# A change to a kernel

A Trainium2 kernel in raw Bass. Each change is traced through the code before it is run; then its result is given, and at the end why.

## The inputs

From the reference program:

~~~python
D_MODEL = 2048
BATCH = 1
SEQ = 256
DEPTH = 1
GRID_W = 64
CTX_LEN = 256
D_FF = 5632
N_MOD = 9
EPS = 1e-6
HG_WIDTH = D_MODEL // 2
HG_HEADS = 8
HG_DK = HG_WIDTH // HG_HEADS
HG_DV = HG_WIDTH // HG_HEADS
CHUNK = 64
HY_WIDTH = D_MODEL - HG_WIDTH
FILT_EMB = 33
FILT_ORDER = 64
DECAY_TARGET = 1e-2
DECAY_FAST_PCT = 0.3
DECAY_SLOW_PCT = 1.5
COL_Q = 3 * HG_WIDTH
COL_G = 4 * HG_WIDTH
COL_HY = 5 * HG_WIDTH
IN_COLS = 5 * HG_WIDTH + 3 * HY_WIDTH
kernel_name = 'hybrid_hgrn2_hyena_macaron_dit'
F32 = jnp.float32
_drawn_inputs = setup_inputs
def setup_inputs(seed: int = 0) -> dict:
    key = jax.random.key(seed)
    ks = iter(jax.random.split(key, 40))
    def nrm(shape, scale):
        return jax.random.normal(next(ks), shape, F32) * scale
    def gain(shape):
        return 1.0 + nrm(shape, 0.02)
    return {
        'x': nrm((BATCH, SEQ, D_MODEL), 1.0),
        'c': nrm((BATCH, D_MODEL), 1.0),
        'ctx': nrm((BATCH, CTX_LEN, D_MODEL), 1.0),
        'c_ctx': nrm((D_MODEL,), 1.0),
        'ada_w': nrm((DEPTH, D_MODEL, N_MOD * D_MODEL), D_MODEL ** -0.5),
        'ada_b': nrm((DEPTH, N_MOD * D_MODEL), 0.02),
        'norm_ffn1': gain((DEPTH, D_MODEL)),
        'ffn1_w1': nrm((DEPTH, D_MODEL, D_FF), D_MODEL ** -0.5),
        'ffn1_w3': nrm((DEPTH, D_MODEL, D_FF), D_MODEL ** -0.5),
        'ffn1_w2': nrm((DEPTH, D_FF, D_MODEL), D_FF ** -0.5),
        'norm_mix': gain((DEPTH, D_MODEL)),
        'w_in': nrm((DEPTH, D_MODEL, IN_COLS), D_MODEL ** -0.5),
        'hg_lb_logits': nrm((2, DEPTH + 1, HG_WIDTH), 0.5),
        'hg_norm': gain((DEPTH, HG_WIDTH)),
        'hy_conv_w': nrm((DEPTH, 3, 3 * HY_WIDTH), 3 ** -0.5),
        'hy_conv_b': nrm((DEPTH, 3 * HY_WIDTH), 0.02),
        'filt_w1': nrm((DEPTH, FILT_EMB, FILT_ORDER), FILT_EMB ** -0.5),
        'filt_b1': nrm((DEPTH, FILT_ORDER), 0.1),
        'filt_w2': nrm((DEPTH, FILT_ORDER, FILT_ORDER), FILT_ORDER ** -0.5),
        'filt_b2': nrm((DEPTH, FILT_ORDER), 0.1),
        'filt_w3': nrm((DEPTH, FILT_ORDER, FILT_ORDER), FILT_ORDER ** -0.5),
        'filt_b3': nrm((DEPTH, FILT_ORDER), 0.1),
        'filt_freq': 1.0 + nrm((DEPTH, FILT_ORDER), 0.1),
        'filt_w_out': nrm((DEPTH, FILT_ORDER, 4 * HY_WIDTH), FILT_ORDER ** -0.5),
        'hy_d': nrm((DEPTH, 2, HY_WIDTH), 0.1),
        'w_out': nrm((DEPTH, D_MODEL, D_MODEL), D_MODEL ** -0.5),
        'norm_ffn2': gain((DEPTH, D_MODEL)),
        'ffn2_w1': nrm((DEPTH, D_MODEL, D_FF), D_MODEL ** -0.5),
        'ffn2_w3': nrm((DEPTH, D_MODEL, D_FF), D_MODEL ** -0.5),
        'ffn2_w2': nrm((DEPTH, D_FF, D_MODEL), D_FF ** -0.5),
        'final_norm': gain((D_MODEL,)),
    }
def setup_inputs(seed=0):
    import zlib
    import numpy as np
    out = dict(_drawn_inputs(seed))
    spreads = {}
    factors = {'ctx': 3.244,
     'norm_ffn1': 5.679,
     'norm_mix': 4.281,
     'hg_norm': 22.471,
     'hy_conv_b': 64.0,
     'filt_b1': 4.866,
     'filt_b2': 3.637,
     'filt_b3': 4.102,
     'filt_freq': 8.0,
     'norm_ffn2': 22.208,
     'final_norm': 7.88}
    for name, (base, spread) in spreads.items():
        noise = np.random.default_rng([zlib.crc32(name.encode()), seed]).standard_normal(out[name].shape)
        drawn = base * np.exp(spread * noise) if base else spread * noise
        out[name] = __import__('jax').numpy.asarray(drawn.astype(out[name].dtype))
    for name, factor in factors.items():
        out[name] = (out[name] * factor).astype(out[name].dtype)
    return out
~~~

## The kernel

This version passes the check below. Parts that the changes do not touch are left out, as marked.

~~~python
from contextlib import ExitStack
import numpy as np
import concourse.bass as bass
from concourse import mybir
F32 = mybir.dt.float32
F32R = mybir.dt.float32r
I32 = mybir.dt.int32
ACT = mybir.ActivationFunctionType
ALU = mybir.AluOpType
P = 128
D = 2048
KB = D // P
SEQ = 256
CTX = 256
TB = SEQ // P
# ... lines 16 to 21 left out
HEADS = 8
# ... lines 23 to 25 left out
HY = D - HG
GRID_W = 64
FILT_EMB = 33
FILT_ORDER = 64
LEVELS = 8
UNIT = 1024
RING = 4
KG = KB // 4
TWO_PI = 2.0 * np.pi
# ... lines 35 to 48 left out
WIDE = 8
PLAIN = range(ADA_UNITS)
# ... lines 51 to 59 stand in the diff
    n2 = 2 * SEQ
    t = np.arange(SEQ, dtype=np.float64)
# ... lines 62 to 70 stand in the diff
    pos = np.arange(SEQ, dtype=np.float32)
    tt = pos / np.float32(SEQ - 1)
# ... lines 73 to 81 stand in the diff
    masks = np.concatenate(masks, 1).astype(np.int32)
    return {
        "t_dft": np.ascontiguousarray(dft),
        "t_fold": np.ascontiguousarray(fold),
        "t_emb": np.ascontiguousarray(z),
        "t_window": np.ascontiguousarray(window),
        "t_mask": np.ascontiguousarray(masks),
        "t_ident": np.eye(P, dtype=np.float32),
# ... lines 90 to 100 left out
def build(nc, i, out):
    with ExitStack() as life:
        def sem(name):
            return life.enter_context(nc.semaphore(name))
        def sb(name, shape, dt=F32, scope=life):
            return scope.enter_context(nc.sbuf_tensor(name, shape, dt))
# ... lines 107 to 127 left out
        tok_sq, tok_sum, tok_root, tok_rstd = (pairs4[:, c0:c0 + n] for c0, n in ((8, 8), (16, 4), (20, 4), (24, 4)))
# ... lines 129 to 143 left out
        ffn1 = ExitStack()
        y_res = sb("y_res", [P, KB, CTX], scope=ffn1)
# ... lines 146 to 161 stand in the diff
        yin = sb("yin", [P, TB, D], scope=tok_in)
        tok_in.close()
        taps = sb("taps", [P, TB, 2, 512], scope=first)
        tabs = sb("tabs", [P, TB, 2, 512], scope=first)
        tsum = sb("tsum", [P, TB, 512], scope=first)
        tdif = sb("tdif", [P, TB, 512], scope=first)
        spec_out = sb("spec_out", [P, 4, 512], scope=first)
        ada_even = [states[:, 2 * t:2 * t + 2].rearrange("p a n c -> p (a n c)") for t in range(2)]
        ada_wide = ada_raw + raw
        first.close()
        ffn = ExitStack()
        h1_hi = sb("h1_hi", [P, 2, KB, SEQ], F32R, scope=ffn)
        h1_lo = sb("h1_lo", [P, 2, KB, SEQ], F32R, scope=ffn)
# ... lines 175 to 254 left out
        bank = [life.enter_context(nc.psum_tensor(f"bank{n}", [P, 512], F32)) for n in range(8)]
        gate_dram = nc.dram_tensor("gate_row_spill", [KB, P], F32, kind="Internal").ap()
        spec_dram = nc.dram_tensor("spec_spill", [2, P, 4, HY], F32, kind="Internal").ap()
# ... lines 258 to 272 left out
        mlp_in = sem("mlp_in")
        x_in = sem("x_in")
        y_in = sem("y_in")
# ... lines 276 to 284 left out
        fm_pe = sem("fm_pe")
        fm_sin = sem("fm_sin")
        fm_dve = sem("fm_dve")
        fs_in = sem("fs_in")
# ... lines 289 to 291 left out
        fs_l1 = sem("fs_l1")
        fs_asum = sem("fs_asum")
# ... lines 294 to 299 stand in the diff
        def norm_sems(tag, names):
            return {n: sem(f"{tag}_{n}") for n in names}
        STATS, SPLIT = ("sq", "sum", "mean", "root", "rstd"), ("xn", "hi", "lo")
        n1, nctx, n2 = [norm_sems(t, STATS + SPLIT + (("zc",) if t == "nc" else ())) for t in ("n1", "nc", "n2")]
# ... lines 304 to 310 left out
        cs = chain_sems("ctx", ("cur", "gate", "log", "v", "k", "init", "sum", "sumb", "exp", "kd", "tpe", "tok", "st", "stout"))
        xs = chain_sems("hg", ("gate", "log", "v", "k", "init", "sum", "exp", "kq", "score", "pred",
                               "tpe", "tok", "ope", "osq", "mean", "root", "rstd", "on", "mix"))
        ys = chain_sems("hy", ("spec", "tab", "cb", "conv", "fold", "tpe", "ut", "fft", "prod", "yf", "inv", "back", "yl", "z"))
        ms = chain_sems("wout", ("hi", "lo", "done"))
        fin = chain_sems("fin", ("o", "tr", "left", "right", "dma"))
        def load_unit(sy, un, j, src):
# ... lines 318 to 322 left out
            a = src.shape[1]
            sy.dma_start(raw[un.slot(j)][:].rearrange("p (a c) -> p a c", a=a), src).then_inc(raw_in[un.slot(j)], 16)
        def col_src(w, kg, c0):
            return w[kg * 4 * P:(kg + 1) * 4 * P, bass.ds(c0, 256)].rearrange("(k p) c -> p k c", p=P)
# ... lines 327 to 333 left out
        def round_unit(ac, un, j):
            ac.wait_ge(raw_in[un.slot(j)], un.loads(j) * 16)
            ac.wait_ge(w_used, un.number(j) + 1)
            nc.scalar.activation(w_hi[un.slot(j)][:], raw[un.slot(j)][:], ACT.Copy).then_inc(hi_done, 1)
        def rest_unit(ve, un, j):
            ve.wait_ge(hi_done, un.number(j) + 1)
            nc.vector.tensor_tensor(w_lo[un.slot(j)][:], raw[un.slot(j)][:], w_hi[un.slot(j)][:].bitcast(F32),
                                    ALU.subtract).then_inc(lo_done, 1)
# ... lines 342 to 378 left out
        def root_act(ac, s, ntok, at=7):
            ac.wait_ge(s["mean"], 1)
            nc.scalar.activation(root[:, 0:ntok], bank[at][:, 0:ntok], ACT.Sqrt, bias=EPS).then_inc(s["root"], 1)
# ... lines 382 to 385 left out
        def norm_pe(pe, s, ntok, at=7):
# ... lines 387 to 390 left out
        def scaled(ve, s, which, src, tcs, kb, r0=0):
# ... lines 392 to 409 left out
        def modulate_dve(ve, s, which, src, lo, tcs, r0=0, halves_done=1, first=0, end=KB):
# ... lines 411 to 416 left out
        def modulate_act(ac, s, which, hi, tcs, first=0, end=KB):
# ... lines 418 to 466 left out
        def ffn_sync(sy, base, w1, w3, w2, loops):
            un = Units(base)
            first = base == U_FFN1
# ... lines 470 to 508 left out
        def ada_step(ve, ada, it, n, m):
            ada_landed(ve, ada, it, n, m)
            src = ada_raw[m % RING][:]
# ... lines 512 to 519 left out
        def load_wide(sy, g):
            m, half = ada_place(g)
            if g >= WIDE:
                sy.wait_ge(w_used, RING + g - WIDE + 1)
            sy.dma_start(ada_wide[g % WIDE][:], ada_w[m * P:(m + 1) * P, half * HALF:(half + 1) * HALF]
                         ).then_inc(wide_in[g % WIDE], 16)
# ... lines 526 to 562 left out
        def gate_gather(ve, part):
            half = 4 + part
            ve.wait_ge(ada_pe, half + 2)
            for q in range(4):
                lanes = slice(32 * q, 32 * q + 32)
                src = bank[7][lanes, 0:64].rearrange("p (t k q) -> p k t q", t=2, q=4)[:, :, :, q]
# ... lines 569 to 577 left out
        def ada_gather(ve):
            ve.wait_ge(ada_pe, 2 + 4 + 2)
            for q in range(4):
                lanes = slice(32 * q, 32 * q + 32)
                src = bank[7][lanes, :].rearrange("p (i k q) -> p i k q", k=8, q=4)[:, :, :, q]
# ... lines 583 to 591 left out
        def ffn_pe(pe, s, base, hi, lo, parts, last_parts, ntok, loops, split, between=None):
# ... lines 593 to 623 left out
            def down(un, j, jj, c, g_parts):
                g_hi, g_lo = g_parts
                pe.wait_ge(lo_done, un.number(j) + 1)
                for q in range(2):
# ... lines 628 to 630 left out
                    for f in range(FBLK):
                        o, c0 = bank[downs[d % len(downs)]][:], f * 256 + q * P
# ... lines 633 to 736 left out
        def ffn_dve(ve, s, base, g, parts, last_parts, ntok, res, gt, loops, early, sums, mods_ready=None):
# ... lines 738 to 811 left out
            def gate_half(part):
                gate_gather(ve, part)
                k0 = part * 8
                nc.vector.tensor_scalar(gate[:, 0, k0:k0 + 8, :], mods[:, 2, k0:k0 + 8, :], 0.5, None, ALU.mult).then_inc(mod_done, 2)
# ... lines 816 to 899 left out
        @block.sync
        def _(sy):
# ... lines 902 to 918 stand in the diff
            for it in range(PAIRS):
                un = Units(U_CTX, it, 12)
# ... lines 921 to 931 left out
            for a in range(TB):
                for h, (done, before) in enumerate(((fin["left"], 8), (fin["right"], 0))):
# ... lines 934 to 949 left out
        def _(po):
# ... lines 951 to 954 left out
            for tile, r, n, src in ROWS:
                po.dma_start(rows[tile][r:r + n, :], as_rows(src, n)).then_inc(small_in, 16)
            def filter_out(q):
                filt, half = q // 2, q % 2
                if q:
# ... lines 960 to 966 stand in the diff
            po.wait_ge(mod_done, 12)
            po.dma_start(gate_dram.rearrange("k p -> p k"), gate[:, 2, :, 0], allow_slow_non_contiguous=True
                         ).then_inc(fin["o"], 16)
            for kb in range(KB):
                po.wait_ge(fa["bfree"], KB * N_CHUNK + kb + 1)
                nc.gpsimd.tensor_scalar(zc[:, kb, :], y_res[:, kb, :], scale_a[:, 1, kb, 1:2], None, ALU.mult).then_inc(nctx["zc"], 1)
            po.wait_ge(nctx["rstd"], 1)
            for kb in range(KB):
                po.wait_ge(nctx["zc"], kb + 1)
                if kb >= 4:
                    po.wait_ge(nctx["lo"], kb - 3)
                nc.gpsimd.tensor_tensor(xn_at(1, kb, 0), zc[:, kb, :], rstd[:, SEQ:2 * SEQ], ALU.mult).then_inc(nctx["xn"], 1)
            po.wait_ge(cs["st"], PAIRS)
            po.dma_start(mask[:].rearrange("p a c -> p (a c)"), i["t_mask"]).then_inc(ys["tab"], 16)
            for it in range(PAIRS):
                for lv in range(LEVELS):
                    m = 1 << lv
                    shape = [P, SEQ // m, m]
                    for d in range(2):
# ... lines 986 to 988 left out
                        po.wait_ge(xs["exp"], it * 18 + (2 * lv + d + 1))
                        if lv:
                            po.wait_ge(xs["sum"], it * 32 + (4 * lv + 2 * d - 2))
                        nc.gpsimd.tensor_tensor(behind[:, :, d, :], behind[:, :, d, :], other.to_broadcast(shape),
                                                ALU.add).then_inc(xs["sum"], 1)
                        po.wait_ge(xs["sum"], it * 32 + (4 * lv + 2 * d + 1))
                        nc.gpsimd.tensor_tensor(upto[:, :, 1 - d, :], upto[:, :, 1 - d, :], tot.to_broadcast(shape),
                                                ALU.add).then_inc(xs["sum"], 1)
            po.wait_ge(xs["kq"], PAIRS * 10)
            po.dma_start(dfty[:], i["t_fold"]).then_inc(ys["tab"], 16)
            po.wait_ge(xs["ope"], PAIRS)
            for p in range(PAIRS):
                for f in range(2):
                    if p:
                        po.wait_ge(ys["prod"], 4 * (2 * (p - 1) + f + 1))
                    po.dma_start(spec[:, f, :, :, :].rearrange("p a b c -> p (a b) c"),
                                 spec_dram[f][:, :, p * 256:(p + 1) * 256]).then_inc(ys["spec"], 16)
            po.wait_ge(ys["z"], 2 * PAIRS)
            po.wait_ge(fin["o"], 16)
            po.dma_start(gate_row[:], gate_dram.rearrange("(a k) p -> a (k p)", a=1).to_broadcast([P, D])).then_inc(fin["o"], 16)
            po.dma_start(norm_row[:], i["final_norm"].rearrange("(a d) -> a d", a=1).to_broadcast([P, D])).then_inc(fin["o"], 16)
            po.wait_ge(fin["o"], 48)
            for k in range(7):
                dq, t = divmod(k, 2)
                po.wait_ge(fb_["badd"], 2 + 8 * (N_CHUNK - 1) + k + 1)
# ... lines 1014 to 1027 stand in the diff
            return q if r == 0 and 0 <= q < 4 else None
        TURN_OUT_AT = (3, 5, 7)
        @block.tensor
        def _(pe):
# ... lines 1032 to 1040 left out
            def layer(n):
                if n:
# ... lines 1043 to 1050 stand in the diff
                if g >= 4:
                    pe.wait_ge(tr_out, g - 3)
                for k in range(2):
                    for a in range(TB):
                        kb = 2 * (g % 8) + k
                        ins = nc.tensor.transpose(bank[g % 4][:, k * 256 + a * P:k * 256 + (a + 1) * P],
                                                  src[:, a, kb * P:(kb + 1) * P], ident[:])
                ins.then_inc(tr_done, 1)
            def unit(g):
# ... lines 1060 to 1065 left out
                for b in range(2):
                    lanes = 32 * (2 * (m % 2) + b)
                    ins = nc.tensor.matmul(bank[SUMS_AT[nth % 2]][lanes:lanes + 32, :], c_wide[:, m, :],
# ... lines 1069 to 1071 left out
            def to_columns(nth):
                pe.wait_ge(ada_row, nth + 1)
                if nth == 0:
                    pe.wait_ge(c_split, 2)
                    pe.wait_ge(fm_sin, 3)
# ... lines 1077 to 1083 left out
            def raw_taps(q, a):
                if q == 0:
                    pe.wait_ge(fm_sin, 3)
                    pe.wait_ge(tr_out, 16)
                else:
                    pe.wait_ge(fs_out, 4 * q - 2 + 2 * a)
# ... lines 1090 to 1096 stand in the diff
                if q == 1:
                    pe.wait_ge(n1["rstd"], 2)
                else:
                    pe.wait_ge(ada_out, (2, 0, 3, 4)[q])
                for blk in range(4):
                    ins = nc.tensor.matmul(bank[4][:, blk:blk + 1], tabs[:, 0, 0, blk * P:(blk + 1) * P], one_col,
# ... lines 1103 to 1123 stand in the diff
                if o == NORM_AT:
                    pe.wait_ge(fs_inv, 2)
                    pe.wait_ge(n1["sum"], 5)
# ... lines 1127 to 1139 stand in the diff
            ffn_pe(pe, fa, U_FFN1, lambda k: h1_hi[:, :, k, :], lambda k: h1_lo[:, :, k, :], (g1_hi, g1_lo), g1_last, 512, F1_LOOPS,
                   n1["lo"], lambda j: j == 0 and to_columns(ADA_BEFORE - 1))
            pe.wait_ge(ada_out, 8)
            pe.wait_ge(nctx["sum"], KB - 2)
            for t in (1, 0):
                for n, part in enumerate((sq_sum, sq[0], sq[1])):
# ... lines 1146 to 1150 left out
            def ctx_tokens(it, n):
# ... lines 1152 to 1155 left out
                for h in range(2):
                    for a in range(TB):
                        src = cv[:, h, a * P:(a + 1) * P] if n == 2 else ckd[:, n, h, a * P:(a + 1) * P]
                        ins = nc.tensor.transpose(bank[3 + n][:, (2 * h + a) * P:(2 * h + a + 1) * P], src, ident[:])
# ... lines 1160 to 1212 left out
            def hg_read(it):
# ... lines 1214 to 1220 left out
                for n in range(4):
                    for h in range(2):
                        for a in range(TB):
                            at = 2 * h + a
# ... lines 1225 to 1256 left out
            def hy_forward(p, f):
                if p == 0 and f == 0:
                    pe.wait_ge(ys["tab"], 32)
# ... lines 1260 to 1311 left out
            pe.wait_ge(n2["sum"], KB // 2 - 1)
            for n, part in enumerate((sq_sum, sq[1])):
                if n:
                    turn_in(0)
                    turn_in(1)
                    pe.wait_ge(n2["sq"], KB // 2)
# ... lines 1318 to 1320 left out
            ins.then_inc(n2["mean"], 1)
# ... lines 1322 to 1328 left out
            ffn_pe(pe, fb_, U_FFN2, lambda k: h2[:, k, 0, :], lambda k: h2[:, k, 1, :], g2_parts, g2_last, 256, F2_LOOPS,
                   n2["lo"], turn_rest)
        @block.scalar
        def _(ac):
            ac.sem_inc(hi_done, ADA_UNITS)
            ac.sem_inc(cs["stout"], 1)
            ac.sem_inc(cs["v"], 1)
# ... lines 1336 to 1344 stand in the diff
            ac.wait_ge(small_act, 1)
            ac.wait_ge(memsets, 4)
# ... lines 1347 to 1353 stand in the diff
                nc.scalar.activation(dst[:, 2 * (g % 8):2 * (g % 8) + 2, :].rearrange("p a c -> p (a c)"),
                                     bank[g % 4][:], ACT.Copy).then_inc(tr_out, 1)
            def square_tokens(n):
                ac.wait_ge(x_in if n < 4 else y_in, 16)
                src = (xin if n < 4 else yin)[:, n // 2 % 2, n % 2 * 1024:(n % 2 + 1) * 1024]
                if n >= 2:
                    ac.wait_ge(n1["sq"], n - 1)
                nc.scalar.activation((sq2 if n % 2 else xn2)[:], src, ACT.Square, accum_out=tok_sq[:, n:n + 1]).then_inc(n1["sq"], 1)
# ... lines 1362 to 1366 left out
            def row_out(nth):
                ac.wait_ge(w_used, RING + KB * (nth + 1))
# ... lines 1369 to 1391 stand in the diff
                if o == ROOT_AT:
                    ac.wait_ge(n1["sum"], 1)
                    nc.scalar.activation(tok_root, tok_sum, ACT.Sqrt, scale=1.0 / D, bias=EPS).then_inc(n1["root"], 1)
                if o == SPREAD_AT:
                    ac.wait_ge(n1["mean"], 1)
                    nc.scalar.activation(rstd[:], bank[4][:], ACT.Copy).then_inc(n1["rstd"], 1)
                if o in ROW_AT:
                    row_out(ROW_AT.index(o))
# ... lines 1400 to 1411 stand in the diff
            row_out(ADA_BEFORE - 1)
            round_unit(ac, Units(U_FFN1), 1)
# ... lines 1414 to 1450 left out
            def ctx_decay(it, d):
                ac.wait_ge(cs["sumb" if d else "sum"], it * 16 + 16)
                nc.scalar.activation(cexp[:, d], csum[:, d], ACT.Exp).then_inc(cs["exp"], 1)
            def ctx_out(it, n):
                ac.wait_ge(cs["tpe"], it * 3 + (n + 1))
                nc.scalar.activation(flat(ctok[:, n]), bank[3 + n][:], ACT.Copy).then_inc(cs["tok"], 1)
            def ctx_after(it, j):
                if j == 0:
                    ac.wait_ge(w_used, used(Units(U_CTX, it, 12), 11))
                    nc.scalar.activation(flat(cv[:]), bank[2][:], ACT.Copy).then_inc(cs["v"], 1)
# ... lines 1461 to 1467 left out
                if j == 10:
                    ac.wait_ge(cs["st"], it + 1)
                    nc.scalar.activation(flat(states[:, it]), bank[6][:], ACT.Copy).then_inc(cs["stout"], 1)
# ... lines 1471 to 1542 left out
            def hy_act(p, j):
                if j in CONV_AT[p]:
# ... lines 1545 to 1550 left out
                    for b in range(2):
                        c0 = c * 8 + b * 4
# ... lines 1553 to 1620 left out
            for t in range(TB):
                ac.wait_ge(nf["rstd"], t + 2)
                nc.scalar.activation(xt[:, t, 0:1024], xt[:, t, 0:1024], ACT.Copy, scale=tok_rstd[:, t:t + 1]).then_inc(fin["left"], 1)
        @block.vector
        def _(ve):
# ... lines 1626 to 1635 left out
            def bounds():
# ... lines 1637 to 1642 left out
                for n in range(2):
                    nc.vector.tensor_tensor(lbe[:, n], logits[:, :, n], lbt[:], ALU.subtract).then_inc(lb_dve, 1)
            def lanes():
# ... lines 1646 to 1652 left out
            def bounds_rest():
# ... lines 1654 to 1659 left out
                nc.vector.tensor_tensor(lb[:], lbe[:, 0], lbt[:], ALU.mult).then_inc(lb_dve, 1)
                ve.wait_ge(lb_dve, 6)
                for d in range(2):
                    by_pair = lb[:, d, :].rearrange("p (a h) -> p a h", h=2)
                    nc.vector.tensor_copy(hg_cols[:, :, 2 * d:2 * d + 2], by_pair)
                    nc.vector.tensor_scalar(hg_cols[:, :, 4 + 2 * d:6 + 2 * d], by_pair, -1.0, 1.0, ALU.mult, ALU.add)
                nc.vector.tensor_copy(hg_cols[:, :, 8:10], cols[1][:, 80:88].rearrange("p (a h) -> p a h", h=2))
                for part in range(3):
                    for w in range(4):
                        c0 = w * 24 + part * 8
                        dst = hy_cols[:, :, part * 8:(part + 1) * 8].rearrange("p a (b w) -> p a b w", w=4)[:, :, :, w]
                        ins = nc.vector.tensor_copy(dst, cols[2][:, c0:c0 + 8].rearrange("p (a b) -> p a b", b=2))
                ins.then_inc(lb_dve, 1)
            MAGIC = 1.5 * 2.0 ** 23
            C1 = 6.28125
            C2 = float(np.float32(TWO_PI - C1))
            C3 = float(np.float32(TWO_PI - C1 - C2))
            PI = float(np.nextafter(np.float32(np.pi), np.float32(0)))
# ... lines 1678 to 1701 stand in the diff
                    ve.wait_ge(n1["sq"], 8)
                elif a == 0:
                    ve.wait_ge(fs_abs, 2 * q)
                half = q % 2
                for n in range(2 * a, 2 * a + 2):
                    ve.wait_ge(fs_taps_pe, 4 * q + n + 1)
                    nc.vector.tensor_tensor(taps[:, n // 2, n % 2, :], bank[n][:],
                                            window[:, n // 2, half * 512:(half + 1) * 512], ALU.mult).then_inc(fs_taps, 1)
                if a:
                    ve.wait_ge(fs_taps, 4 * q + 4)
                    nc.vector.memset(taps[0:1, 0, 1, :], 0.0).then_inc(fs_tz, 1)
# ... lines 1713 to 1722 stand in the diff
                    nc.vector.tensor_tensor(tabs[:, 0], tabs[:, 0], tabs[:, 1], ALU.add).then_inc(fs_asum, 1)
                else:
                    ve.wait_ge(fs_asum, 2 * q + 1)
                    nc.vector.tensor_tensor(tabs[:, 0, 0], tabs[:, 0, 0], tabs[:, 0, 1], ALU.add).then_inc(fs_asum, 1)
            def inverse(q):
# ... lines 1728 to 1732 left out
                nc.vector.tensor_tensor(hy_cols[:, a0:a0 + 2, 28 + 2 * filt:30 + 2 * filt], l1,
                                        cols[2][:, blk:blk + 4].rearrange("p (a b) -> p a b", b=2), ALU.mult).then_inc(fs_inv, 1)
            def take(nth):
                half = HALF_ORDER[nth]
                ada_finish(ve, half, 4, nth)
                if half >= 2:
                    k0 = half % 2 * 8
                    g = C_GAIN[0] + k0
                    nc.vector.scalar_tensor_tensor(
                        out=scale_a[:, 0, k0:k0 + 8, :], in0=mods[:, 1, k0:k0 + 8, :], scalar=1.0,
                        in1=cols[1][:, g:g + 8].rearrange("p (k a) -> p k a", a=1).to_broadcast([P, 8, 2]),
                        op0=ALU.add, op1=ALU.mult).then_inc(mod_done, 3)
# ... lines 1745 to 1751 left out
            for o in range(ADA_UNITS):
                if o in ANGLES_AT:
                    angles(ANGLES_AT.index(o))
                if o - 1 in ANGLES_AT:
                    angles_rest(ANGLES_AT.index(o - 1))
                if o == 10:
                    bounds()
                if o == 36:
                    bounds_rest()
                    lanes()
                if o in TAKE_AT:
                    take(TAKE_AT.index(o))
                if o == SUM_AT:
# ... lines 1765 to 1767 left out
                if o == DIAG_AT:
# ... lines 1769 to 1771 left out
                    for n in range(4):
                        nc.vector.tensor_scalar(xn[0][:, n * P:(n + 1) * P], ident[:], tok_rstd[:, n:n + 1], float(D),
                                                ALU.mult, ALU.mult).then_inc(n1["sum"], 1)
# ... lines 1775 to 1782 stand in the diff
                    odd(q)
                if o in INVERSE_AT:
                    inverse(INVERSE_AT.index(o))
                if o == MOD_FIRST:
                    ve.wait_ge(mod_done, 3)
                    ve.wait_ge(n1["rstd"], 2)
                    scaled1(0)
# ... lines 1790 to 1796 stand in the diff
            rest_unit(ve, Units(U_FFN1), 0)
            scaled1(7)
            low1(6)
            rest_unit(ve, Units(U_FFN1), 1)
            ve.wait_ge(fs_dma, 16 * 4)
# ... lines 1802 to 1818 left out
            def norm_scale(which, m, streams):
                g = C_GAIN[which]
                for t in range(streams):
                    nc.vector.scalar_tensor_tensor(out=scale_a[:, which, :, t], in0=mods[:, m, :, t], scalar=1.0,
                                                   in1=cols[1][:, g:g + KB], op0=ALU.add, op1=ALU.mult)
            def mixer_mods():
# ... lines 1825 to 1830 left out
                nc.vector.tensor_scalar(gate[:, 2, :, 0], mods[:, 8, :, 0], 0.5, None, ALU.mult).then_inc(mod_done, 1)
# ... lines 1832 to 1838 left out
            def ctx_keys(it, d):
                ve.wait_ge(cs["exp"], it * 2 + (d + 1))
# ... lines 1841 to 1843 left out
                nc.vector.tensor_tensor(ckd[:, d], ck[:, d], cexp[:, d], ALU.mult).then_inc(cs["kd"], 1)
            for it in range(PAIRS):
# ... lines 1846 to 1848 left out
                for j in range(12):
# ... lines 1850 to 1864 left out
                    if j in (4, 6, 8, 10):
                        k = (j - 4) // 2
                        ve.wait_ge(nx["hi"], it * 4 + (k + 1))
                        nc.vector.scalar_tensor_tensor(
# ... lines 1869 to 1871 left out
                            op0=ALU.add, op1=ALU.subtract).then_inc(nx["lo"], 1)
# ... lines 1873 to 1951 left out
            def hy_edges(p, c):
                ve.wait_ge(ys["cb"], 3 * p + c + 1)
                for b in range(2):
                    c0 = c * 8 + b * 4
# ... lines 1956 to 1962 left out
            def hy_fold(p, f):
# ... lines 1964 to 1969 left out
                src = zg if f else conv[p % 2][:, 0]
# ... lines 1971 to 1984 left out
            def hy_gated(p, f):
# ... lines 1986 to 1990 left out
                src = zg if f else conv[p % 2][:, 0]
                dst = mix[:, HEADS + 2 * p:HEADS + 2 * p + 2, :] if f else zg[:]
# ... lines 1993 to 2087 left out
~~~

## The check

Each version is built for the chip and then run in the instruction-level simulator with its race detector on. The run must end, and the outputs must be finite and agree with the reference within bounds. A version can fail by a data race, a semaphore race, a deadlock, NaN or inf, wrong values, a read of memory that it has not written, or a refusal by the build. The simulator fills memory that was never written with NaN and refuses most reads of bytes that still belong to an earlier tile.

## Change 1, to the kernel above

~~~diff
--- before.py
+++ after.py
@@ -51,9 +51,8 @@
 HALF_ORDER = (0, 2, 1, 3)
 def ada_place(g):
     return g % KB, HALF_ORDER[g // KB]
-SPEC_FIRST, SPEC_EVERY = 15, 10
-T_COS, T_SIN = 0, 512
-T_COLS = 1024
+SPEC_FIRST, SPEC_EVERY = 12, 10
+T_COLS = 4 * P
 C_COS, C_SIN, C_BACK_RE, C_BACK_IM = 0, SEQ, 2 * SEQ, 3 * SEQ
 C_COLS = 4 * SEQ
 def shape_tables():
@@ -62,9 +61,11 @@
     odd = 2 * np.arange(SEQ) + 1
     def blocks(m):
         return m.reshape(TB, P, m.shape[1]).transpose(1, 0, 2).reshape(P, -1)
-    ang = np.pi * ((np.arange(SEQ)[:, None] * odd[None, :]) % (2 * n2)) / n2
+    by_parity = np.concatenate([np.arange(0, SEQ, 2), np.arange(1, SEQ, 2)])
+    ang = np.pi * ((by_parity[:, None] * odd[None, :P]) % (2 * n2)) / n2
     dft = np.concatenate([blocks(m) for m in (np.cos(ang), np.sin(ang))], 1).astype(np.float32)
-    from_centre = np.pi * (t[:P, None] + 0.5) * odd[None, :] / n2
+    mirrored = np.concatenate([odd[:P], odd[:P - 1:-1]])
+    from_centre = np.pi * (t[:P, None] + 0.5) * mirrored[None, :] / n2
     half_cos, half_sin = np.cos(from_centre), -np.sin(from_centre)
     weight = 2.0 / n2
     fold = np.concatenate([half_cos, half_sin, blocks(weight * half_cos.T), blocks(weight * half_sin.T)], 1).astype(np.float32)
@@ -73,9 +74,9 @@
     bands = (FILT_EMB - 1) // 2
     fb = np.linspace(1e-4, bands - 1, bands, dtype=np.float32)
     a = np.float32(2 * np.pi / SEQ) * pos[:, None] * fb[None, :]
-    z = np.concatenate([tt[:, None], np.cos(a), -np.sin(a)], 1).T.astype(np.float32)
+    z = np.concatenate([tt[:, None], np.cos(a), -np.sin(a)], 1)[by_parity].T.astype(np.float32)
     deltas = np.abs(np.linspace(np.log(1e-2) / 1.5, np.log(1e-2) / 0.3, HY, dtype=np.float32))
-    window = blocks(np.exp(-tt[:, None] * deltas)).astype(np.float32)
+    window = blocks(np.exp(-tt[:, None] * deltas)[by_parity]).astype(np.float32)
     i = np.arange(P)
     masks = [((i[:, None] // (2 * m) == i[None, :] // (2 * m)) & (i[:, None] // m != i[None, :] // m))
              for m in (1, 2, 4, 8, 16, 32, 64)]
@@ -146,16 +147,16 @@
         ada_raw = [sb(f"ada_raw{s}", [P, UNIT], scope=ffn1) for s in range(RING)]
         first = ExitStack()
         dft = sb("dft", [P, T_COLS], scope=first)
-        dft_free = sb("dft_free", [P, 1280], scope=first)
+        dft_free = sb("dft_free", [P, 1792], scope=first)
         c_wide = sb("c_wide", [P, KB, 32], scope=first)
         emb = sb("emb", [FILT_EMB, SEQ], scope=first)
         window = sb("window", [P, TB, HY], scope=first)
         fw1 = sb("fw1", [FILT_EMB, FILT_ORDER], scope=first)
-        fw23 = sb("fw23", [FILT_ORDER, 2, FILT_ORDER], scope=first)
-        fbias = sb("fbias", [FILT_ORDER, 4], scope=first)
-        fout = sb("fout", [FILT_ORDER, 2, 512], scope=first)
-        hid = [sb(f"hid{n}", [FILT_ORDER, SEQ], scope=first) for n in range(3)]
-        ang = [sb(f"ang{n}", [FILT_ORDER, SEQ], scope=first) for n in range(4)]
+        fw23 = sb("fw23", [FILT_ORDER, 3, FILT_ORDER], scope=first)
+        fbias = sb("fbias", [P, 4], scope=first)
+        fout = sb("fout", [P, 512], scope=first)
+        hid = [sb(f"hid{n}", [P, SEQ], scope=first) for n in range(3)]
+        ang = [sb(f"ang{n}", [P, SEQ], scope=first) for n in range(4)]
         row_sum = states[:, 0:1].rearrange("p a n c -> p (a n c)")
         tok_in = ExitStack()
         xin = sb("xin", [P, TB, D], scope=tok_in)
@@ -294,6 +295,7 @@
         fs_sum = sem("fs_sum")
         fs_inv = sem("fs_inv")
         fs_spec = sem("fs_spec")
+        fs_even = sem("fs_even")
         fs_out = sem("fs_out")
         fs_dma = sem("fs_dma")
         fs_tz = sem("fs_tz")
@@ -902,17 +904,16 @@
             for r, src in C_ROWS:
                 sy.dma_start(rows[3][r:r + 16, :], as_rows(src, 16)).then_inc(c_in, 16)
             sy.dma_start(ident[:], i["t_ident"]).then_inc(c_in, 16)
+            sy.dma_start(xin[:], i["x"][0].rearrange("(a p) d -> p a d", p=P)).then_inc(x_in, 16)
             for g in range(4):
                 load_wide(sy, g)
-            sy.dma_start(xin[:], i["x"][0].rearrange("(a p) d -> p a d", p=P)).then_inc(x_in, 16)
-            for g in range(4, 7):
+            sy.dma_start(yin[:], i["ctx"][0].rearrange("(a p) d -> p a d", p=P)).then_inc(y_in, 16)
+            for g in range(4, 8):
                 load_wide(sy, g)
-            sy.dma_start(yin[:], i["ctx"][0].rearrange("(a p) d -> p a d", p=P)).then_inc(y_in, 16)
-            load_wide(sy, 7)
             sy.dma_start(window[:].rearrange("p a c -> p (a c)"), i["t_window"]).then_inc(window_in, 16)
-            load_wide(sy, 8)
-            load_wide(sy, 9)
             sy.dma_start(dft[:], i["t_dft"]).then_inc(dft_in, 16)
+            for g in range(8, 10):
+                load_wide(sy, g)
             for g in range(10, ADA_UNITS):
                 load_wide(sy, g)
             ffn_sync(sy, U_FFN1, i["ffn1_w1"][0], i["ffn1_w3"][0], i["ffn1_w2"][0], F1_LOOPS)
@@ -960,7 +961,7 @@
                     po.wait_ge(fs_taps_pe, 4 * q)
                 for r in range(2):
                     c0 = filt * (2 * HY) + r * HY + half * 512
-                    po.dma_start(fout[:, r, :], i["filt_w_out"][0][:, c0:c0 + 512]).then_inc(fs_in, 16)
+                    po.dma_start(fout[r * FILT_ORDER:(r + 1) * FILT_ORDER, :], i["filt_w_out"][0][:, c0:c0 + 512]).then_inc(fs_in, 16)
             filter_out(0)
             for q in range(1, 4):
                 filter_out(q)
@@ -1014,14 +1015,14 @@
                 nc.gpsimd.tensor_tensor(xt[:, t, dq * 512:(dq + 1) * 512], x_tok[:, t, dq * 512:(dq + 1) * 512],
                                         norm_row[:, dq * 512:(dq + 1) * 512], ALU.mult).then_inc(nf["mean"], 1)
         SMALL = 16 * len(ROWS)
-        MLP_SMALL = 16 * 8
+        MLP_SMALL = 16 * 11
         SUMS_AT = (6, 7)
-        SPEC_BANKS = (0, 1, 2, 3)
-        LAYER_AT, ANGLES_AT, SINE_AT = (2, 7, 11), (4, 8, 12), (7, 11, 15)
-        TOKENS_AT, EVICT_AT = (4, 5, 6, 7, 9, 10, 11, 12), (7, 8, 9, 10, 12, 13, 14, 15)
-        SQUARES_AT, SUM_AT, ROOT_AT, DIAG_AT, NORM_AT, SPREAD_AT = (6, 7, 8, 9, 14, 15, 16, 17), 20, 22, 26, 34, 37
-        ROW_AT, TURN_AT, TAKE_AT = (18, 34, 50), (20, 43, 53), (24, 46, 56)
-        L1_AT, INVERSE_AT = (27, 38, 48, 59), (31, 42, 52, 63)
+        FILT_AT = (FILT_ORDER, FILT_ORDER, P)
+        LAYER_AT, ANGLES_AT, SINE_AT = (2, 4, 8), (2, 4, 8), (4, 7, 11)
+        TOKENS_AT, EVICT_AT = (4, 4, 6, 6, 8, 8, 10, 10), (4, 4, 6, 6, 8, 8, 10, 10)
+        SQUARES_AT, SUM_AT, ROOT_AT, DIAG_AT, NORM_AT, SPREAD_AT = (5, 5, 7, 7, 11, 11, 12, 12), 20, 21, 22, 28, 29
+        ROW_AT, TURN_AT, TAKE_AT = (17, 33, 49), (18, 36, 52), (19, 37, 53)
+        L1_AT, INVERSE_AT = (22, 32, 42, 54), (23, 33, 43, 55)
         MOD_FIRST, MOD_EARLY = 56, 5
         def spec_step(o, after):
             q, r = divmod(o - SPEC_FIRST - after, SPEC_EVERY)
@@ -1043,8 +1044,9 @@
                     pe.wait_ge(fm_sin, n)
                 else:
                     pe.wait_ge(mlp_in, MLP_SMALL)
-                nc.tensor.matmul(bank[4][0:FILT_ORDER, 0:SEQ], fw1[:] if n == 0 else fw23[:, n - 1, :],
-                                 emb[:] if n == 0 else hid[n - 1][:], start=True, stop=True).then_inc(fm_pe, 1)
+                weights = fw1[:] if n == 0 else fw23[:, 0, :] if n == 1 else fw23[:, 1:3, :].rearrange("p a c -> p (a c)")
+                nc.tensor.matmul(bank[4][0:FILT_AT[n], 0:SEQ], weights, emb[:] if n == 0 else hid[n - 1][0:FILT_ORDER, :],
+                                 start=True, stop=True).then_inc(fm_pe, 1)
             def tokens(g):
                 src = xin if g < 8 else yin
                 pe.wait_ge(x_in if g < 8 else y_in, 16)
@@ -1090,7 +1092,8 @@
                     pe.wait_ge(fs_taps, 4 * q)
                 pe.wait_ge(fs_in, 32 * (q + 1))
                 for r in range(2):
-                    nc.tensor.matmul(bank[2 * a + r][:], hid[2][:, a * P:(a + 1) * P], fout[:, r, :],
+                    own = slice(r * FILT_ORDER, (r + 1) * FILT_ORDER)
+                    nc.tensor.matmul(bank[2 * a + r][:], hid[2][own, a * P:(a + 1) * P], fout[own, :],
                                      start=True, stop=True).then_inc(fs_taps_pe, 1)
             def l1_norm(q):
                 pe.wait_ge(fs_asum, 2 * q + 2)
@@ -1103,21 +1106,21 @@
                                            start=(blk == 0), stop=True, skip_group_check=True)
                 ins.then_inc(fs_l1, 1)
             def spectra(q, o):
-                tab, part = ((T_COS, tsum), (T_COS + P, tsum), (T_SIN, tdif), (T_SIN + P, tdif))[o]
-                pe.wait_ge(fs_sum, 2 * q + (2 if part is tdif else 1))
+                part = (tsum, tdif)[o]
+                pe.wait_ge(fs_sum, 2 * q + o + 1)
                 pe.wait_ge(dft_in, 16)
                 for a in range(TB):
-                    ins = nc.tensor.matmul(bank[SPEC_BANKS[o]][:],
-                                           dft[:, tab + a * SEQ:tab + a * SEQ + P], part[:, a, :],
-                                           start=(a == 0), stop=(a == 1))
+                    ins = nc.tensor.matmul(bank[2 * o + a][:], dft[:, (2 * o + a) * P:(2 * o + a + 1) * P], part[:, a, :],
+                                           start=True, stop=True)
                 ins.then_inc(fs_spec, 1)
             pe.wait_ge(memsets, 3)
             for o in range(ADA_UNITS):
                 if o in LAYER_AT:
                     layer(LAYER_AT.index(o))
-                if o in TOKENS_AT:
-                    for g in range(2):
-                        tokens(2 * TOKENS_AT.index(o) + g)
+                for n, at in enumerate(TOKENS_AT):
+                    if o == at:
+                        tokens(2 * n)
+                        tokens(2 * n + 1)
                 if o == 8:
                     for n in range(3):
                         turn(n, small_in)
@@ -1127,13 +1130,13 @@
                     nc.tensor.matmul(bank[4][:], ones_d[:], xn[0], start=True, stop=True).then_inc(n1["mean"], 1)
                 if o in TURN_AT:
                     to_columns(TURN_AT.index(o))
-                for a in range(2):
-                    if (q := spec_step(o, a)) is not None:
-                        raw_taps(q, a)
+                if (q := spec_step(o, 0)) is not None:
+                    raw_taps(q, 0)
+                    raw_taps(q, 1)
                 if o in L1_AT:
                     l1_norm(L1_AT.index(o))
-                for n in range(4):
-                    if (q := spec_step(o, 5 + n)) is not None:
+                for n in range(2):
+                    if (q := spec_step(o, 4 + 2 * n)) is not None:
                         spectra(q, n)
                 unit(o)
             pe.wait_ge(fs_out, 16)
@@ -1336,9 +1339,12 @@
             ac.dma_start(emb[:], i["t_emb"]).then_inc(mlp_in, 16)
             ac.dma_start(fw1[:], i["filt_w1"][0]).then_inc(mlp_in, 16)
             for n, name in enumerate(("filt_b1", "filt_b2", "filt_b3", "filt_freq")):
-                ac.dma_start(fbias[:, n:n + 1], i[name][0].rearrange("(p a) -> p a", a=1)).then_inc(mlp_in, 16)
+                for r in range(2 if n >= 2 else 1):
+                    ac.dma_start(fbias[r * FILT_ORDER:(r + 1) * FILT_ORDER, n:n + 1], i[name][0].rearrange("(p a) -> p a", a=1)
+                                 ).then_inc(mlp_in, 16)
             ac.dma_start(fw23[:, 0, :], i["filt_w2"][0]).then_inc(mlp_in, 16)
-            ac.dma_start(fw23[:, 1, :], i["filt_w3"][0]).then_inc(mlp_in, 16)
+            for r in range(2):
+                ac.dma_start(fw23[:, 1 + r, :], i["filt_w3"][0]).then_inc(mlp_in, 16)
             ac.wait_ge(cols_done, 1)
             nc.scalar.activation(silu_c[:, :, 0], cols[3][:, 0:16], ACT.Silu)
             nc.scalar.activation(silu_c[:, :, 1], cols[3][:, 16:32], ACT.Silu).then_inc(small_act, 1)
@@ -1347,7 +1353,7 @@
             nc.scalar.activation(c_wide[:, :, 0:2], silu_c[:], ACT.Copy).then_inc(small_act, 1)
             def sine(n):
                 ac.wait_ge(fm_dve, 7 * (n + 1))
-                nc.scalar.activation(hid[n][:], ang[n % 2][:], ACT.Sin).then_inc(fm_sin, 1)
+                nc.scalar.activation(hid[n][0:FILT_AT[n], :], ang[n % 2][0:FILT_AT[n], :], ACT.Sin).then_inc(fm_sin, 1)
             def evict(g):
                 ac.wait_ge(tr_done, g + 1)
                 dst = x_res if g < 8 else y_res
@@ -1369,23 +1375,25 @@
                 if nth:
                     ac.wait_ge(ada_pe, nth + 1)
                 nc.scalar.activation(row_sum, bank[SUMS_AT[nth % 2]][:], ACT.Copy).then_inc(ada_row, 1)
-            def spectrum(q, n):
-                if q and n == 0:
+            def evens(q, o):
+                if q and o == 0:
                     ac.wait_ge(fs_dma, 16 * q)
-                ac.wait_ge(fs_spec, 4 * q + n + 1)
-                nc.scalar.activation(spec_out[:, n, :], bank[SPEC_BANKS[n]][:], ACT.Copy).then_inc(fs_out, 1)
-                if n == 3:
-                    ac.wait_ge(fs_out, 4 * q + 4)
-                    dst = spec_dram[q // 2][:, :, q % 2 * 512:(q % 2 + 1) * 512]
-                    ac.dma_start(dst, spec_out[:]).then_inc(fs_dma, 16)
+                ac.wait_ge(fs_spec, 2 * q + o + 1)
+                nc.scalar.activation(spec_out[:, 2 * o, :], bank[2 * o][:], ACT.Copy).then_inc(fs_even, 1)
+            def spill(q):
+                ac.wait_ge(fs_out, 4 * q + 4)
+                dst = spec_dram[q // 2][:, :, q % 2 * 512:(q % 2 + 1) * 512]
+                ac.dma_start(dst, spec_out[:]).then_inc(fs_dma, 16)
             for o in range(ADA_UNITS):
                 if o in SINE_AT:
                     sine(SINE_AT.index(o))
-                if o in EVICT_AT:
-                    for g in range(2):
-                        evict(2 * EVICT_AT.index(o) + g)
-                if o in SQUARES_AT:
-                    square_tokens(SQUARES_AT.index(o))
+                for n, at in enumerate(EVICT_AT):
+                    if o == at:
+                        evict(2 * n)
+                        evict(2 * n + 1)
+                for n, at in enumerate(SQUARES_AT):
+                    if o == at:
+                        square_tokens(n)
                 if o == 16:
                     ac.wait_ge(lb_dve, 3)
                     nc.scalar.activation(lbe[:], lbe[:], ACT.Exp).then_inc(small_act, 1)
@@ -1400,12 +1408,14 @@
                 for a in range(2):
                     if (q := spec_step(o, 5 + a)) is not None:
                         absolute(q, a)
-                for n in range(4):
-                    if (q := spec_step(o, 8 + n)) is not None:
-                        spectrum(q, n)
+                for n in range(2):
+                    if (q := spec_step(o, 7 + n)) is not None:
+                        evens(q, n)
+                if (q := spec_step(o, 9)) is not None:
+                    spill(q)
                 if 0 <= o - MOD_FIRST - 2 < MOD_EARLY + 1:
                     if o == MOD_FIRST + 2:
-                        ac.wait_ge(fs_spec, 16)
+                        ac.wait_ge(fs_spec, 8)
                     modulate_act(ac, n1, 0, n1["hi_ap"], (0, 1), o - MOD_FIRST - 2, o - MOD_FIRST - 1)
             round_unit(ac, Units(U_FFN1), 0)
             modulate_act(ac, n1, 0, n1["hi_ap"], (0, 1), 6, 7)
@@ -1678,24 +1688,26 @@
             def angles(n):
                 ve.wait_ge(mlp_in, MLP_SMALL)
                 ve.wait_ge(fm_pe, n + 1)
-                a, k = ang[2], ang[3]
-                nc.vector.tensor_scalar(a[:], bank[4][0:FILT_ORDER, 0:SEQ], fbias[:, n:n + 1], fbias[:, 3:4],
+                lanes = FILT_AT[n]
+                a, k = ang[2][0:lanes, :], ang[3][0:lanes, :]
+                nc.vector.tensor_scalar(a, bank[4][0:lanes, 0:SEQ], fbias[0:lanes, n:n + 1], fbias[0:lanes, 3:4],
                                         ALU.add, ALU.mult).then_inc(fm_dve, 1)
                 ve.wait_ge(fm_dve, 7 * n + 1)
-                nc.vector.tensor_scalar(k[:], a[:], 1.0 / TWO_PI, MAGIC, ALU.mult, ALU.add).then_inc(fm_dve, 1)
+                nc.vector.tensor_scalar(k, a, 1.0 / TWO_PI, MAGIC, ALU.mult, ALU.add).then_inc(fm_dve, 1)
                 ve.wait_ge(fm_dve, 7 * n + 2)
-                nc.vector.tensor_scalar(k[:], k[:], MAGIC, None, ALU.subtract).then_inc(fm_dve, 1)
+                nc.vector.tensor_scalar(k, k, MAGIC, None, ALU.subtract).then_inc(fm_dve, 1)
                 ve.wait_ge(fm_dve, 7 * n + 3)
             def angles_rest(n):
-                r, a, k = ang[n % 2], ang[2], ang[3]
+                lanes = FILT_AT[n]
+                r, a, k = ang[n % 2][0:lanes, :], ang[2][0:lanes, :], ang[3][0:lanes, :]
                 for m, (c, src) in enumerate(((C1, a), (C2, r))):
-                    nc.vector.scalar_tensor_tensor(out=r[:], in0=k[:], scalar=-c, in1=src[:], op0=ALU.mult, op1=ALU.add
+                    nc.vector.scalar_tensor_tensor(out=r, in0=k, scalar=-c, in1=src, op0=ALU.mult, op1=ALU.add
                                                    ).then_inc(fm_dve, 1)
                     ve.wait_ge(fm_dve, 7 * n + 4 + m)
-                nc.vector.scalar_tensor_tensor(out=a[:], in0=k[:], scalar=-C3, in1=r[:], op0=ALU.mult, op1=ALU.add
+                nc.vector.scalar_tensor_tensor(out=a, in0=k, scalar=-C3, in1=r, op0=ALU.mult, op1=ALU.add
                                                ).then_inc(fm_dve, 1)
                 ve.wait_ge(fm_dve, 7 * n + 6)
-                nc.vector.tensor_scalar(r[:], a[:], PI, -PI, ALU.min, ALU.max).then_inc(fm_dve, 1)
+                nc.vector.tensor_scalar(r, a, PI, -PI, ALU.min, ALU.max).then_inc(fm_dve, 1)
             def window_taps(q, a):
                 if q == 0:
                     ve.wait_ge(window_in, 16)
@@ -1713,10 +1725,17 @@
             def even(q):
                 ve.wait_ge(fs_tz, q + 1)
                 if q:
-                    ve.wait_ge(fs_spec, 4 * q)
+                    ve.wait_ge(fs_spec, 2 * q)
                 nc.vector.tensor_tensor(tsum[:], taps[:, :, 0, :], taps[:, :, 1, :], ALU.add).then_inc(fs_sum, 1)
             def odd(q):
                 nc.vector.tensor_tensor(tdif[:], taps[:, :, 1, :], taps[:, :, 0, :], ALU.subtract).then_inc(fs_sum, 1)
+            def spectrum(q, o):
+                ve.wait_ge(fs_even, 2 * q + o + 1)
+                evens, odds = spec_out[:, 2 * o, :], bank[2 * o + 1][:]
+                first, second = (odds, evens) if o else (evens, odds)
+                nc.vector.tensor_tensor(spec_out[:, 2 * o + 1, :], first, second, ALU.subtract).then_inc(fs_out, 1)
+                ve.wait_ge(fs_out, 4 * q + 2 * o + 1)
+                nc.vector.tensor_tensor(evens, evens, odds, ALU.add).then_inc(fs_out, 1)
             def tabs_sum(q, n):
                 if n == 0:
                     ve.wait_ge(fs_abs, 2 * q + 2)
@@ -1775,8 +1794,11 @@
                 for a in range(2):
                     if (q := spec_step(o, 2 + a)) is not None:
                         window_taps(q, a)
-                    if (q := spec_step(o, 8 + a)) is not None:
+                    if (q := spec_step(o, 6 + a)) is not None:
                         tabs_sum(q, a)
+                for n in range(2):
+                    if (q := spec_step(o, 7 + n)) is not None:
+                        spectrum(q, n)
                 if (q := spec_step(o, 4)) is not None:
                     even(q)
                 if (q := spec_step(o, 5)) is not None:
@@ -1790,7 +1812,7 @@
                     scaled1(1)
                 if 0 <= o - MOD_FIRST - 3 < MOD_EARLY:
                     if o == MOD_FIRST + 3:
-                        ve.wait_ge(fs_spec, 16)
+                        ve.wait_ge(fs_spec, 8)
                     low1(o - MOD_FIRST - 3)
                     scaled1(o - MOD_FIRST - 1)
             low1(5)
~~~

### Trace

**Step 1. Hunks in order.**
- Constants: `SPEC_FIRST` 15→12; `T_COS`, `T_SIN` go; `T_COLS` 1024→512.
- Tables: `t_dft` holds 128 frequencies with times sorted by parity; `t_fold` uses `mirrored` frequencies; `t_emb`, `t_window` follow `by_parity`.
- SBUF: `dft` shrinks, `dft_free` grows; `fw23` has 3 blocks; `fbias`, `fout`, `hid`, `ang` span 128 lanes.
- New semaphore `fs_even`.
- Sync queue: loads reordered. Pool: `fout` halves go to lanes 0-63 and 64-127.
- Schedule tuples change; `MLP_SMALL` = 16·11; `SPEC_BANKS` goes; `FILT_AT` is new.
- PE: `layer`, `raw_taps`, `spectra`, loop positions.
- ACT: doubled DMAs, `sine` lanes, `evens`/`spill` replace `spectrum`, `fs_spec` 16→8.
- DVE: `angles` lanes, `even` threshold, new `spectrum`, `fs_spec` 8.

**Step 2. Is the parity transform right?** θ = π·t·odd/512. Frequency 255−p has odd' = 512−odd, so its angle is πt−θ. The cosine becomes (−1)^t cos θ: evens minus odds. The sine becomes −(−1)^t sin θ: odds minus evens. The code has `first, second = (odds, evens) if o else (evens, odds)` with `ALU.subtract`, which matches both. The sum `evens + odds` gives frequency p. `odd[:P - 1:-1]` runs from index 255 down to 128, 128 entries, so row p of the second block is frequency 255−p in `t_fold` too. `blocks` of a [256,128] matrix yields columns a·128, so cosine occupies 0:256 and sine 256:512, matching `(2 * o + a) * P`.

**Step 3. Is time order consistent?** Embedding columns, window rows and dft rows all use `by_parity`. `hid[2][own, a*P:...]` therefore gives evens for a=0 and odds for a=1. Time 0 is still row 0 of block 0, so `memset(taps[0:1, 0, 1, :], 0.0)` hits the right tap. The L1 sum does not depend on order. Spectra slots 0,1 remain cosine and 2,3 sine, as before. The printed arithmetic agrees.

**Step 4. The MLP.** Loads: emb, fw1, biases 1+1+2+2 = 6, w2 one, w3 two: 11, so 176 is reachable and covers all of them. Layer 2's weights `fw23[:, 1:3, :]` flatten to [64,128], output `bank[4][0:128]`; its operand `hid[1][0:64]` is written by `sine(1)`. `angles(2)` reads `fbias[0:128, 2:3]` and column 3, both written in two halves; columns 0 and 1 are read only on 64 lanes. `sine(2)` writes all 128 lanes of `hid[2]` from `ang[0]`. No unwritten lane is read.

**Step 5. Are the row-64 taps matmuls legal?** Both operands start at partition 64 with K=64. The Trainium skill allows operand starts at 0/32/64/96 to choose the row tile. Its warning is about different row tiles writing one PSUM bank at once; here r=0 and r=1 write banks 2a and 2a+1, so that warning does not apply. `fout` is rewritten only after `fs_taps_pe` ≥ 4q, and PE waits `fs_in` ≥ 32(q+1).

**Step 6. PSUM banks 0-3.** q=0: `raw_taps` at o=12 waits `tr_out` 16, so transposes are evicted. `spectra(0,0)` at 16 waits `fs_sum` 1, which follows all four DVE reads of the tap banks. `evens(0,0)` at 19 waits `fs_spec` 1 and reads bank 0; DVE waits `fs_even` 1 and reads bank 1. For q=1, `raw_taps` a=0 waits `fs_out` 2 and a=1 waits `fs_out` 4. DVE issues two increments per o, so those values mean banks 0,1 and then 2,3 are read; ACT's read of bank 2o precedes through `fs_even`. Last trip, q=3: thresholds 14 and 16−4+... need correcting in the next step.

**Step 7.** For q=3 the waits are 4·3−2 = 10 and 12; spectrum(2,·) raises `fs_out` to 10 after o=0 and 12 after o=1. They agree. The final `fs_out` 16 equals 4·4.

**Step 8. `spec_out` and its producers.** Could DVE read evens early or overwrite during the DMA? `evens(q,0)` waits `fs_dma` 16q, then DVE is ordered behind `fs_even`. The in-place add waits `fs_out` 4q+2o+1, the completion of the subtract. `spill` waits 4q+4. Each `tensor_tensor` has one PSUM input, as the Trainium skill requires. `fs_out` now has DVE as its only printed incrementer.

**Step 9. tsum/tdif.** `even(q)` waits `fs_spec` 2q, that is both groups of q−1, before overwriting; `odd` follows on the same engine. Two increments per q give 8 in total, so `fs_spec` ≥ 8 is reachable.

**Step 10. Does the new schedule deadlock?** Early: layers 2,4,8; `angles_rest` at 3,5,9; sines 4,7,11. `layer(1)` at 4 needs `sine(0)` at ACT 4, needing DVE 3. `layer(2)` at 8 needs ACT 7, needing DVE 5. Tokens at 6 wait `tr_out` up to 4, supplied by evictions at 4; tokens at 10 wait up to 12, supplied at 8. Middle: `row_out(0)` at 17 needs units through 15; `to_columns(0)` at 18; `take(0)` at 19; `l1_norm(0)` at 22 needs `tabs_sum` at 18,19 and `ada_out` 2; inverse at 23. NORM at 28 needs DIAG at 22 and inverse 23; SPREAD at 29; `l1_norm(1)` at 32 needs `n1["rstd"]` 2. Last: spectra 46, 48; `row_out(2)` at 49 needs unit 47; spectrum 49, 50; spill 51; columns 52, take 53, L1 54, inverse 55. Every printed dependency points backwards or to a sibling that does not point back.

**Step 11. Bank 4 order.** layer, columns, L1(0), NORM, L1(1), columns, L1(2), columns, L1(3): the old sequence. Which bank `turn` uses at o=8, now after `layer(2)`, is on left-out lines.

**Step 12. Overlay of `h1` on `first`.** In 4-byte columns: `dft` 0-512, `dft_free` to 2304, later small tiles end at 7688; taps 7688-9736, tabs to 11784, tsum to 12808, tdif to 13832, `spec_out` to 15880. Total falls by 448 columns. `h1_lo` starts at 8192. If stream 0 holds x, early lows 0-4 cover 8192-9472, inside taps. Is ACT still reading taps? DVE already waited `fs_abs` 8 in `tabs_sum(3,0)`, and `fs_spec` 8. `low1(6)` covers 9728-9984 and now touches tabs; `inverse(3)` at 55 follows PE's last read in `l1_norm(3)`. Early hi blocks 0-5 cover 0-1536: dft, guarded by `fs_spec` 8, then the unused `dft_free`. The tsum and `spec_out` ranges come after the printed `fs_dma` 64 wait.

**Step 13. xin/yin overlay.** They cover 7688-15880. Taps writes wait `n1["sq"]` 8 and, through `fs_taps_pe`, PE's `tr_out` 16; later buffers follow from taps. The load reorder changes no count: `load_wide` runs g=0..63 in order.

**Step 14. Weighing.** No fault is found on the printed lines. The riskiest new access is DVE's read of `bank[2 * o + 1]` and ACT-written `spec_out[:, 2 * o, :]`, closed by `ve.wait_ge(fs_even, 2 * q + o + 1)`. Residual doubt lies in left-out waits and the `turn` bank. The forecast is a pass.

Verdict before the run: it passes the check (chance of passing: 85 in 100).

### Result

The version failed with a data race.

~~~text
RaceCondition: Single-core race (core 0)
WRITE(h1_lo) without proper synchronization with prior op READ(spec_out) that updates fs_dma to 64, but this WRITE only waited on fs_dma >= 48. The prior op is SDMA packets on HWDGE queue of Activation (qActDynamicHW) engines 0,1,2,3,4,5,6,7,8,9,10,11,12,13,14,15 (#14 on engine 0).
Prior Instruction I-13301 : ACT DMACopy wait:S[fs_out]>=16 out=[dt.float32@spec_spill_set+524800:[[1024, 512], [1, 1], [1, 512]]] in=[dt.float32@spec_out_set:[[2048, 128], [512, 4], [1, 512]]] queue=qActDynamicHW mode=Copy oob_is_err=True cce_op=AluOpType.bypass single_packet=False ant_dge_precooked=False  update:S[fs_dma]+=16
Current Instruction I-16092 : DVE TensorScalarPtr out=[dt.float32r@h1_lo_set+5632:[[8192, 128], [1, 256]]] in=[dt.float32@xn2_set+256:[[1024, 128], [1, 256]], dt.float32@mods_set+13:[[288, 128], [1, 1]], dt.float32@h1_hi_set+5632:[[8192, 128], [1, 256]]] op0=AluOpType.add reverse0=False op1=AluOpType.subtract reverse1=False apply_transpose=False is_tensor_scalar_addr=False is_scalar_tensor_tensor=True is_tensor_tensor_scan=False negate_second_output=False  update:S[n1_lo]++1
~~~

## Trying a fix

The write is `low1(6)`: `h1_lo` offset 5632 = 4096 + 6·256, so stream 1, block 6. `h1_lo` starts at column 8192 of the overlaid space, so the write covers 13824-14080. Change 1 adds 64 columns to `fw23` and takes 512 from `fout`; `spec_out` therefore starts 448 columns earlier, near 13832 instead of 14280. The shorter `fout` set the fault off. `spill(3)` still reads `spec_out` until `fs_dma` reaches 64, while DVE has seen only 48: `ve.wait_ge(fs_dma, 16 * 4)` stands after `low1(6)`. Blocks 0-5 of stream 1 end at 13824, in `tsum` and `tdif`, covered by `fs_spec` 8. With this layout kept, the repair needs the DMA's completion before block 6. Moving the existing wait supplies it without padding and leaves the early blocks alone.

~~~diff
--- before.py
+++ after.py
@@ -1819,7 +1819,7 @@
             rest_unit(ve, Units(U_FFN1), 0)
             scaled1(7)
+            ve.wait_ge(fs_dma, 16 * 4)
             low1(6)
             rest_unit(ve, Units(U_FFN1), 1)
-            ve.wait_ge(fs_dma, 16 * 4)
             low1(7)
             rest_unit(ve, Units(U_FFN1), 2)
~~~

With the wait ahead of `low1(6)`, all four spills have finished before DVE writes into `spec_out`, and later blocks keep the same cover. No count or size changes. ACT issues `spill(3)` at o=51, after DVE's `spectrum(3, 1)` at 50, and neither needs `low1(6)`, so the wait cannot deadlock. Block 6 of stream 0 now touches `tabs`, whose last PE read precedes `inverse(3)`. The remaining risk is a second overlay fault or wrong value that this race hid. Chance of passing: 88 in 100.

The patched version passed the check.

The run confirms that, with the wait moved ahead of `low1(6)`, the race reported by the check is gone and no second fault shows; the patched version was not run on a chip. The patch cures the fault, since the spill's read is now complete before the write. It gives up the overlap of `spill(3)` with `low1(6)` and with the following `rest_unit`, which needs no such wait. The change itself stays whole. The claim in the try that the last PE read of `tabs` precedes `inverse(3)` rests on left-out lines of `inverse`; the clean run agrees with it.

## Why change 1 failed

A compute engine may write bytes handed to a later tile only after the last reader of those bytes in the earlier tile is known to be done. The rule comes from the message; the Trainium skill's page on DMA agrees that only the full semaphore increment shows completion. Before the change the placement alone protected these lines, not a wait.

On a chip nothing orders the two either, so a late spill could carry wrong words; not run, and timing may usually hide it.

The trace in hindsight. Step 12 went wrong. It had the layout right to within a few columns, then checked only stream 0: "If stream 0 holds x, early lows 0-4 cover 8192-9472". It closed the rest with "The tsum and `spec_out` ranges come after the printed `fs_dma` 64 wait", without computing which write reaches them.

The printed code shows both streams in use: `h1_lo` is `[P, 2, KB, SEQ]`, `modulate_act` is called with `(0, 1)`, and `ffn_pe` takes `h1_lo[:, :, k, :]` with 512 tokens. Stream 1 block k starts at 8192 + 4096 + 256k. The order of the calls was printed too: `low1(6)`, then `rest_unit`, then the `fs_dma` wait, which the patched version places first.

For tsum the sentence is wrong as well: early low writes reach it, and tdif after it, before that wait, covered by `fs_spec` 8 instead. Step 8 cleared `spec_out` only against its own producers. Step 14 forecast a pass on this basis and placed the remaining doubt in left-out waits and the `turn` bank, while the missing order stood in the printed lines. Step 6 gives a threshold of 14 for q=3, which step 7 corrects to 10 and 12.

To carry over. When a change resizes tiles in a closed scope whose space later tiles reuse, recompute each later write's byte range, every stream and block of it, against the shifted tiles, and check that the wait covering each newly overlapped tile's last reader, a DMA included, stands before that write.
